# A change to a kernel

A Trainium2 kernel in Tile. Each change is traced through the code before it is run; then its result is given, and at the end why.

## The inputs

From the reference program:

~~~python
D_MODEL = 1024
BATCH = 1
SEQ = 256
DEPTH = 1
HEAD_DIM = 64
NSA_HEADS = 8
NSA_KV_GROUPS = 2
NSA_REP = NSA_HEADS // NSA_KV_GROUPS
CMP_BLOCK = 32
CMP_STRIDE = 16
CMP_HIDDEN = 128
SLC_BLOCK = 64
SLC_TOP = 16
NSA_WINDOW = 512
NSA_QBLOCK = 64
FORCE_SCORE = 1.0e4
DIL_CONFIGS = ((128, 1), (512, 4), (2048, 16))
DIL_GROUPS = 3
DIL_HEADS_PER_GROUP = 4
DIL_HEADS = DIL_GROUPS * DIL_HEADS_PER_GROUP
DIL_QBLOCK = 128
D_FF = 2816
CONV_WIDTH = 3
RMS_EPS = 1e-6
NEG_INF = -1e30
D_IN = (NSA_HEADS * HEAD_DIM + 6 * NSA_KV_GROUPS * HEAD_DIM + 3 * NSA_HEADS
        + 3 * DIL_HEADS * HEAD_DIM + 2 * D_MODEL)
kernel_name = "hybrid_nsa_dilated_gated_merge"
_drawn_inputs = setup_inputs
def setup_inputs(seed: int = 0) -> dict:
    key = jax.random.key(seed)
    ks = jax.random.split(key, 20)
    f = jnp.float32
    dh = HEAD_DIM
    def nrm(k, shape, scale):
        return jax.random.normal(k, shape, f) * scale
    return {
        "x": jax.random.normal(ks[0], (BATCH, SEQ, D_MODEL), f),
        "g_mix": 1.0 + nrm(ks[1], (DEPTH, D_MODEL), 0.01),
        "w_in": nrm(ks[2], (DEPTH, D_MODEL, D_IN), D_MODEL ** -0.5),
        "pe_cmp_k": nrm(ks[3], (DEPTH, CMP_BLOCK, dh), 0.1),
        "w_cmp_k1": nrm(ks[4], (DEPTH, CMP_BLOCK * dh, CMP_HIDDEN), (CMP_BLOCK * dh) ** -0.5),
        "w_cmp_k2": nrm(ks[5], (DEPTH, CMP_HIDDEN, dh), CMP_HIDDEN ** -0.5),
        "pe_cmp_v": nrm(ks[6], (DEPTH, CMP_BLOCK, dh), 0.1),
        "w_cmp_v1": nrm(ks[7], (DEPTH, CMP_BLOCK * dh, CMP_HIDDEN), (CMP_BLOCK * dh) ** -0.5),
        "w_cmp_v2": nrm(ks[8], (DEPTH, CMP_HIDDEN, dh), CMP_HIDDEN ** -0.5),
        "w_proj_nsa": nrm(ks[9], (DEPTH, NSA_HEADS * dh, D_MODEL), (NSA_HEADS * dh) ** -0.5),
        "w_proj_dil": nrm(ks[10], (DEPTH, DIL_HEADS_PER_GROUP * dh, D_MODEL), (DIL_HEADS_PER_GROUP * dh) ** -0.5),
        "w_out": nrm(ks[11], (DEPTH, D_MODEL, D_MODEL), D_MODEL ** -0.5),
        "g_ffn": 1.0 + nrm(ks[12], (DEPTH, D_MODEL), 0.01),
        "w_up": nrm(ks[13], (DEPTH, D_MODEL, 2 * D_FF), D_MODEL ** -0.5),
        "conv_w": nrm(ks[14], (DEPTH, CONV_WIDTH, D_FF), CONV_WIDTH ** -0.5),
        "conv_b": nrm(ks[15], (DEPTH, D_FF), 0.01),
        "w_down": nrm(ks[16], (DEPTH, D_FF, D_MODEL), D_FF ** -0.5),
        "g_final": 1.0 + nrm(ks[17], (D_MODEL,), 0.01),
    }
def setup_inputs(seed=0):
    import zlib
    import numpy as np
    out = dict(_drawn_inputs(seed))
    spreads = {}
    factors = {'g_mix': 8.0,
     'pe_cmp_k': 8.0,
     'pe_cmp_v': 9.743,
     'g_ffn': 30.866,
     'conv_b': 41.613,
     'g_final': 33.064}
    for name, (base, spread) in spreads.items():
        noise = np.random.default_rng([zlib.crc32(name.encode()), seed]).standard_normal(out[name].shape)
        drawn = base * np.exp(spread * noise) if base else spread * noise
        out[name] = __import__('jax').numpy.asarray(drawn.astype(out[name].dtype))
    for name, factor in factors.items():
        out[name] = (out[name] * factor).astype(out[name].dtype)
    return out
~~~

## The kernel

This version passes the check below. Parts that the changes do not touch are left out, as marked.

~~~python
from contextlib import ExitStack
import numpy as np
import concourse.bass as bass
import concourse.bacc as bacc
import concourse.masks as masks
import concourse.tile as tile
from concourse import mybir
from concourse.bass_utils import run_bass_kernel_spmd
F32 = mybir.dt.float32
F32R = mybir.dt.float32r
I32 = mybir.dt.int32
AF = mybir.ActivationFunctionType
OP = mybir.AluOpType
PSUM = bass.MemoryType.PSUM
S = 256
# ... lines 16 to 26 left out
SLOPE_B = [float(s) for s in (2.0 ** (-8.0 * np.arange(1, 13) / 12)).astype(np.float32)]
DIL = [((0, 0), (2, 0)), ((1, 0), (0, 1)), ((2, 1), (1, 1)), ((0, 2), (2, 2)), ((1, 2), (0, 3)), ((2, 3), (1, 3))]
INS = ["x", "g_mix", "w_in", "pe_cmp_k", "w_cmp_k1", "w_cmp_k2", "pe_cmp_v", "w_cmp_v1", "w_cmp_v2",
       "w_proj_nsa", "w_proj_dil", "w_out", "g_ffn", "w_up", "conv_w", "conv_b", "w_down", "g_final"]
def blocks(w):
# ... lines 32 to 39 left out
    for c in (1304, 2072):
        cols = [(c + (4 * g + s) * 64, c + (4 * g + s) * 64 + 64) for pair in DIL for g, s in pair]
# ... lines 42 to 46 left out
    for j in range(NF + LAG):
        if j < NF:
            b += [kc(wu, (c, c + 256)) for c in (j * 256, DFF + j * 256)]
        if j >= LAG:
            b.append(kc(wd[(j - LAG) * 256:(j - LAG + 1) * 256], (0, D)))
    return [m.reshape(128, -1) for m in b]
def small(w):
    def t(v):
        return v.reshape(-1, 128).T
    return np.concatenate([t(w["g_mix"]), t(w["g_ffn"]), t(w["conv_b"]), t(w["conv_w"]), t(w["pe_cmp_k"]),
                           t(w["pe_cmp_v"]), w["w_cmp_k2"][0], w["w_cmp_v2"][0]], axis=1)
class Unit:
    def __init__(self, n, mm, evac=None, split=None, pre=None):
        self.n, self.mm, self.evac, self.split, self.pre = n, mm, evac, split, pre
        self.raw = self.hi = self.lo = None
def build(ctx, tc, a, out):
    nc = tc.nc
    V, A, P, T = nc.vector, nc.scalar, nc.gpsimd, nc.tensor
    const = ctx.enter_context(tc.tile_pool(name="const", bufs=1))
    wraw = ctx.enter_context(tc.tile_pool(name="wraw", bufs=3))
    wsp = ctx.enter_context(tc.tile_pool(name="wsp", bufs=3))
    ps = ctx.enter_context(tc.tile_pool(name="ps", bufs=2, space=PSUM))
    ctx.enter_context(tc.manual_schedule())
    def pd(shape, tag="d"):
        return ps.tile([128] + shape, F32, name="ps_" + tag, tag=tag, bufs=1 if tag == "s" else 2)
    xT = const.tile([128, 8, S], F32, name="xT")
    sm_ = const.tile([128, 264], F32, name="small")
    ident = const.tile([128, 128], F32, name="ident")
    masks.make_identity(nc, ident)
# ... lines 76 to 84 left out
    def split_hi(u, c0=0, c1=None):
        c1 = c1 or u.n
        A.activation(u.hi[:, c0:c1], u.raw[:, c0:c1], AF.Copy)
# ... lines 88 to 110 left out
    def parts(groups, w_stationary=True, start=True, stop=True):
        banks = set()
        for (bank, po, ks) in groups:
            for (wh, wl, xh, xl) in ks:
                for x in (xh, xl):
                    l, r = (wh, x) if w_stationary else (x, wh)
                    T.matmul(po, l, r, start=start and bank not in banks, stop=False, skip_group_check=True)
                    banks.add(bank)
        for (bank, po, ks) in groups:
            for n, (wh, wl, xh, xl) in enumerate(ks):
                l, r = (wl, xh) if w_stationary else (xh, wl)
                T.matmul(po, l, r, start=False, stop=stop and n == len(ks) - 1, skip_group_check=True)
# ... lines 123 to 126 left out
    hTh = const.tile([128, 8, S], F32R, name="hTh")
    hTl = const.tile([128, 8, S], F32R, name="hTl")
# ... lines 129 to 132 left out
    def split_x(kt, g):
        A.activation(hTh[:, kt], xT[:, kt], AF.Copy, scale=g[:, kt:kt + 1])
        V.scalar_tensor_tensor(hTl[:, kt], xT[:, kt], g[:, kt:kt + 1], hTh.bitcast(F32)[:, kt],
                               op0=OP.mult, op1=OP.subtract)
    def mean_sq(acc, tag):
        p = pd([2], tag)
        for t in range(2):
            T.matmul(p[:, t:t + 1], acc[:, t * 128:(t + 1) * 128], inv_d, start=True, stop=True)
        return p
    def rstd_of(p, name):
        rs = const.tile([128, 2], F32, name=name)
        A.activation(rs, p, AF.Identity, bias=epsc)
        P.tensor_tensor(out=rs, in0=rs, in1=nhalf, op=OP.pow)
        return rs
    def rows_of(rs, name, tag):
        p = pd([S], tag)
        for t in range(2):
            T.matmul(p[:, t * 128:(t + 1) * 128], rs[:, t:t + 1].to_broadcast([128, 128]), ident,
                     start=True, stop=True)
        R = const.tile([128, S], F32, name=name)
        A.activation(R, p, AF.Copy)
# ... lines 154 to 156 left out
    st = ExitStack()
    att = st.enter_context(tc.tile_pool(name="att", bufs=1))
    qa = att.tile([128, 4, S], F32, name="qa")
    Vn = att.tile([128, 2, 280], F32, name="Vn")
    qb = att.tile([128, 6, S], F32, name="qb")
    kb = att.tile([128, 6, S], F32, name="kb")
    vb = att.tile([128, 2, 3, 256], F32, name="vb")
    QS = att.tile([128, 8, S], F32R, name="QS")
    KH = att.tile([128, 2, 2, S], F32R, name="KH")
    KL = att.tile([128, 2, S], F32R, name="KL")
    XC = att.tile([128, 4, 520], F32R, name="XC", tag="MB")
    gates = att.tile([128, 2, 24], F32, name="gates")
    oah = att.tile([128, 4, S], F32R, name="oah")
    oal = att.tile([128, 4, S], F32R, name="oal")
    obh = att.tile([128, 2, S], F32R, name="obh")
    obl = att.tile([128, 2, S], F32R, name="obl")
    rt = {}
    def mmT(u, tiles, k, xh, xl, tag="d"):
        p = pd([len(tiles), S], tag)
        wh, wl = w3(u, k)
        parts([(0, p[:, i], [(wh[:, kt, c * 128:c * 128 + 128], wl[:, kt, c * 128:c * 128 + 128], xh[:, kt], xl[:, kt])
                             for kt in range(k)]) for i, c in enumerate(tiles)])
# ... lines 179 to 181 left out
    def mm_chunks(chunks, hooks=()):
        def f(u):
            hk = dict(hooks)
            u.p = pd([2, S])
            wh, wl = w3(u, 8)
            k0 = 0
            for n in chunks:
                for q, (l, r) in enumerate(((wh, hTh), (wl, hTh), (wh, hTl))):
                    for i in range(2):
                        for kt in range(k0, k0 + n):
                            T.matmul(u.p[:, i], l[:, kt, i * 128:i * 128 + 128], r[:, kt],
                                     start=kt == 0 and i == 0 and q == 0, stop=kt == 7 and q == 2,
                                     skip_group_check=True)
# ... lines 195 to 198 left out
    def mm_nat(u, n):
        wh, wl = w3(u, 8)
        if 2 * n <= 512:
            p = pd([2, n])
            u.p = [p[:, 0], p[:, 1]]
        else:
            p = pd([2, 512], "s")
# ... lines 206 to 210 left out
    def ev_cmp(u):
        R = rt["R"]
        t = att.tile([128, 2, 2, 128], F32, name="E", tag="E", bufs=2)
        f = att.tile([128, 4, 256], F32, name="PT", tag="PT", bufs=2)
        for i in range(2):
            p = u.p[:, i].rearrange("p (s two) -> p two s", two=2)
            Rv = R.rearrange("p (s two) -> p two s", two=2)
            for g in range(2):
                for par in range(2):
                    V.tensor_tensor(out=t[par * 64:par * 64 + 64, i, g, :], in0=p[g * 64:g * 64 + 64, par],
                                    in1=Rv[g * 64:g * 64 + 64, par], op=OP.mult)
            for hf in range(2):
                P.tensor_tensor(out=f[:, 2 * i + hf].rearrange("p (c m) -> p c m", m=8),
                                in0=t[:, i].rearrange("p g (c m) -> p (g c) m", m=8),
                                in1=peT[:, None, i * 16 + hf * 8:i * 16 + hf * 8 + 8].to_broadcast([128, 32, 8]),
                                op=OP.add)
        xr["f"] = f
    def split_cmp(i):
        f = xr["f"][:, 2 * i:2 * i + 2]
        hi, lo = XC[:, 2 * i:2 * i + 2, 0:256], XC[:, 2 * i:2 * i + 2, 256:512]
        A.activation(hi, f, AF.Copy)
        P.tensor_sub(lo, f, XC.bitcast(F32)[:, 2 * i:2 * i + 2, 0:256])
    def mm_first(u):
        split_tiles(units[2])
        split_range(units[2], 0, 1120)
        ps_ = [pd([2, S]) for _ in range(2)]
        k0 = 0
        for n in CHUNKS:
            for v in range(2):
# ... lines 240 to 242 left out
                for q, (l, r) in enumerate(((wh, hTh), (wl, hTh), (wh, hTl))):
                    for i in range(2):
                        for kt in range(k0, k0 + n):
                            T.matmul(u.p[:, i], l[:, kt, i * 128:i * 128 + 128], r[:, kt],
                                     start=kt == 0 and i == 0 and q == 0, stop=kt == 7 and q == 2,
                                     skip_group_check=True)
# ... lines 249 to 252 left out
    units.append(Unit(2048, mm_first, ev_cmp))
    def ev_k(dst, lo, n=2, scale=None):
        def f(u):
            if scale is None:
                V.tensor_tensor(out=dst[:, lo:lo + n], in0=u.p, in1=bc(rt["R"], n), op=OP.mult)
            else:
                V.scalar_tensor_tensor(dst[:, lo:lo + n], u.p, scale, bc(rt["R"], n), op0=OP.mult, op1=OP.mult)
# ... lines 260 to 263 left out
    def ev_ka(u):
        k = att.tile([128, 2, S], F32, name="E", tag="E", bufs=2)
        V.tensor_tensor(out=k, in0=u.p, in1=bc(rt["R"], 2), op=OP.mult)
        for g in range(2):
            h = slice(g * 64, g * 64 + 64)
            o = slice(64 - g * 64, 128 - g * 64)
            A.activation(KH[h, g], k[h], AF.Copy)
            V.tensor_sub(KL[h], k[h], KH.bitcast(F32)[h, g])
            A.activation(KH[o, g], k[h], AF.Copy)
    units.append(Unit(2048, lambda u: None, ev_ka))
# ... lines 274 to 277 left out
    def w1_hi(u):
        for i in range(2):
            d, _, r = w1_parts(u, i)
            A.activation(d[:, :, 0], r, AF.Copy)
# ... lines 282 to 285 left out
    def mm_w1(i):
        def f(u):
            if i == 0:
                rt["ph"] = pd([2, 2, 128])
            p = rt["ph"]
            for m in range(16):
# ... lines 292 to 294 left out
                T.matmul(p[0:64, i].rearrange("p h c -> p (h c)"), x, w[:, m % 8], start=m == 0, stop=m == 15,
                         skip_group_check=True)
        return f
    def ev_v(u):
        for t in range(2):
            A.activation(Vn[:, t, :], u.p[t], AF.Copy, scale=rt["rs"][:, t:t + 1])
    def gates_of():
        A.activation(gates, Vn[:, :, 256:280], AF.Exp, scale=-1.0)
        V.tensor_scalar(gates, gates, 1.0, None, op0=OP.add)
        V.reciprocal(gates, gates)
    units.append(Unit(2240, lambda u: mm_nat(u, 280), ev_v))
    def q_parts(i):
        for g in range(2):
            h = slice(g * 64, g * 64 + 64)
            o = slice(64 - g * 64, 128 - g * 64)
            q = slice(g * 4 + 2 * i, g * 4 + 2 * i + 2)
            A.activation(QS[h, q], qa[h, 2 * i:2 * i + 2], AF.Copy)
            V.tensor_sub(QS[o, q], qa[h, 2 * i:2 * i + 2], QS.bitcast(F32)[h, q])
    units.append(Unit(2048, mm_plain, ev_k(qa, 0, scale=-0.125)))
    units.append(Unit(2048, mm_w1(0), split=(w1_hi, w1_lo)))
    units.append(Unit(2048, mm_plain, ev_k(qa, 2, scale=-0.125)))
    units.append(Unit(2048, mm_w1(1), split=(w1_hi, w1_lo)))
    for i in range(3):
        units.append(Unit(2048, mm_plain, ev_k(qb, 2 * i, scale=-0.125)))
    for i in range(3):
        units.append(Unit(2048, mm_plain, ev_k(kb, 2 * i)))
    def ev_vb(i):
        def f(u):
            for t in range(2):
                A.activation(vb[:, t, i, :], u.p[t], AF.Copy, scale=rt["rs"][:, t:t + 1])
        return f
    for i in range(3):
        units.append(Unit(2048, lambda u: mm_nat(u, 256), ev_vb(i)))
    ML = {}
    def ev_ml(i):
        def f(u):
            ab = i // 4
            if i % 4 == 0:
                ML[ab] = att.tile([128, 8, S], F32, name="ML%d" % ab, tag="MA" if ab == 0 else "MB")
            ev_k(ML[ab], 2 * (i % 4))(u)
        return f
    for i in range(8):
        units.append(Unit(2048, mm_plain, ev_ml(i)))
    mixh, mixl = [], []
    def mix_out(i, h):
        if h == 0:
            mixh.append(att.tile([128, 4, S], F32R, name="mixh", tag="E", bufs=2))
            mixl.append(att.tile([128, 4, S], F32R, name="mixl", tag="PT", bufs=2))
        hs = slice(4 * i + 2 * h, 4 * i + 2 * h + 2)
        ho = slice(2 * h, 2 * h + 2)
        m = ML[0][:, hs]
        V.tensor_tensor(out=m, in0=m, in1=ML[1][:, hs], op=OP.add)
        A.activation(mixh[i][:, ho], m, AF.Copy)
        V.tensor_sub(mixl[i][:, ho], m, mixh[i].bitcast(F32)[:, ho])
    def mm_pd(u):
        for h in range(4):
            p = mmT(u, [2 * h, 2 * h + 1], 2, obh, obl, "do"[h % 2])
            mB = ML[1][:, 2 * h:2 * h + 2]
            V.tensor_tensor(out=mB, in0=p, in1=mB, op=OP.mult)
            if h % 2:
                mix_out(0, h // 2)
    def mm_pn(i):
        def f(u):
            for h in range(2):
                p = mmT(u, [2 * h, 2 * h + 1], 4, oah, oal)
                m = ML[0][:, 4 * i + 2 * h:4 * i + 2 * h + 2]
                V.tensor_tensor(out=m, in0=p, in1=m, op=OP.mult)
# ... lines 362 to 364 left out
    units.append(Unit(2048, mm_pn(0)))
    units.append(Unit(2048, mm_pd))
    units.append(Unit(2048, mm_pn(1)))
    def mm_out(u):
        u.p = pd([2, S], "o")
        wh, wl = w3(u, 8)
        for k in range(4):
            for q, (l, r) in enumerate(((wh, mixh), (wl, mixh), (wh, mixl))):
                for i in range(2):
                    for kt in (2 * k, 2 * k + 1):
                        T.matmul(u.p[:, i], l[:, kt, i * 128:i * 128 + 128], r[kt // 4][:, kt % 4],
                                 start=kt == 0 and i == 0 and q == 0, stop=k == 3 and q == 2, skip_group_check=True)
    def ev_out(c):
        def f(u):
            x = xT[:, 2 * c:2 * c + 2]
            V.tensor_tensor(out=x, in0=x, in1=u.p, op=OP.add)
            for k in range(2):
                split_x(2 * c + k, G2)
            if c == 0:
                rt["sqs"] = att.tile([128, 4, 2, S], F32, name="sqs", tag="MA")
            sq = rt["sqs"][:, c]
            P.tensor_tensor(out=sq, in0=x, in1=x, op=OP.mult)
            if c:
                P.tensor_tensor(out=sq, in0=sq, in1=rt["sq"], op=OP.add)
            rt["sq"] = sq
            if c == 3:
                rt["acc2"] = const.tile([128, S], F32, name="acc2")
                P.tensor_tensor(out=rt["acc2"], in0=sq[:, 0], in1=sq[:, 1], op=OP.add)
        return f
    for c in range(4):
        units.append(Unit(2048, mm_out, ev_out(c)))
    ffn = {}
    def ev_u(j):
        def f(u):
            f_ = ffn["pool"]
            U = f_.tile([128, 2, S + 2], F32, name="U", tag="U", bufs=2)
            V.memset(U[:, :, 0:2], 0.0)
            V.tensor_tensor(out=U[:, :, 2:], in0=u.p, in1=bc(rt["R2"], 2), op=OP.mult)
            C = f_.tile([128, 2, S], F32, name="C", tag="C", bufs=2)
            for c in range(2):
                t = 2 * j + c
                A.activation(C[:, c], U[:, c, 2:], AF.Identity, scale=CW(2, t), bias=CB[:, t:t + 1])
            for w in (1, 0):
                for c in range(2):
                    t = 2 * j + c
                    V.scalar_tensor_tensor(C[:, c], U[:, c, w:w + S], CW(w, t), C[:, c], op0=OP.mult, op1=OP.add)
            ffn["C", j] = C
        return f
    def pre_g(j):
        def f(u):
            C = ffn["C", j]
            A.activation(C, C, AF.Gelu_apprx_tanh)
            V.tensor_tensor(out=C, in0=C, in1=bc(rt["R2"], 2), op=OP.mult)
        return f
    def ev_g(j):
        def f(u):
            f_ = ffn["pool"]
            M = f_.tile([128, 2, S], F32, name="M", tag="M", bufs=2)
            V.tensor_tensor(out=M, in0=u.p, in1=ffn["C", j], op=OP.mult)
            ffn["M", j] = M
        return f
    def post_g(j):
        def f():
            f_ = ffn["pool"]
            M = ffn["M", j]
            h = f_.tile([128, 2, S], F32R, name="ah", tag="ah", bufs=4)
            l = f_.tile([128, 2, S], F32R, name="al", tag="al", bufs=4)
            A.activation(h, M, AF.Copy)
# ... lines 433 to 442 left out
    def mm_down(j):
        def f(u):
            if j == 0:
                s2 = pd([2, 512], "s")
                ta = pd([512], "t")
                tb = pd([512], "t")
# ... lines 449 to 465 left out
    for j in range(NF + LAG):
        if j < NF:
            units.append(Unit(2048, mm_up(j, 0), ev_u(j)))
            units.append(Unit(2048, mm_up(j, 1), ev_g(j), pre=pre_g(j)))
        if j >= LAG:
            units.append(downs[j - LAG])
# ... lines 472 to 475 left out
    tabs = {}
# ... lines 477 to 483 left out
    def tables_pool2():
# ... lines 485 to 489 left out
        bi = att.tile([128, 257], I32, name="bi", tag="TB", bufs=2)
        P.iota(bi[:, 0:256], pattern=[[-1, 256]], base=256, channel_multiplier=1)
        P.iota(bi[:, 256:257], pattern=[[0, 1]], base=0, channel_multiplier=1)
        for j in range(4):
            for g in range(2):
                P.tensor_scalar(TC[:, :, j, g, :], cb, SLOPE_A[g * 4 + j], None, op0=OP.mult)
# ... lines 496 to 499 left out
        TA = att.tile([128, 8, 256], F32, name="TA", tag="MA")
        tabs.update(TC=TC, TA=TA, cb=cb, bi=bi)
    def tables_dve():
        M01 = att.tile([128, 2, 16], F32, name="M01")
        V.tensor_scalar(M01, tabs["cb"], 0.0, None, op0=OP.is_ge)
        pi = att.tile([128, 512], I32, name="pi", tag="TB", bufs=2)
        bi = tabs["bi"]
        for i, r in enumerate((4, 16)):
            V.tensor_scalar(pi[:, i * 256:i * 256 + 256], bi[:, 0:256], r - 1, None, op0=OP.bitwise_and)
        V.tensor_scalar(pen[:, 2:4].rearrange("p a b -> p (a b)"), pi, 0.0, BIG, op0=OP.is_gt, op1=OP.mult)
# ... lines 510 to 514 left out
        tabs.update(M01=M01, mg=mg)
# ... lines 516 to 518 left out
    def table(out, slope, kind):
        V.scalar_tensor_tensor(out, base, slope, pen[:, kind], op0=OP.mult, op1=OP.add)
    def nsa_tables(j):
        for h in (j, j + 4):
            table(tabs["TA"][:, h], SLOPE_A[h], 0)
    cmp_ = {}
    def cmp_sum():
        S2 = att.tile([64, 2, 128], F32, name="S2", tag="c1")
        p = rt["ph"][0:64]
        A.activation(S2, p[:, :, 0], AF.Copy)
        V.tensor_tensor(out=S2, in0=p[:, :, 1], in1=S2, op=OP.add)
        cmp_["S2"] = S2
    def cmp_fold():
        cmp_["cm"] = pd([512], "o")
        p = cmp_["cm"][:, 0:64].rearrange("p (i c) -> p i c", i=2)
        for i in range(2):
            T.matmul(p[:, i], cmp_["S2"][:, i], tabs["E2"], start=True, stop=True)
    def cmp_gelu():
        w = att.tile([128, 3, 64], F32, name="gl")
        x, y, e = w[:, 0], w[:, 1], w[:, 2]
        A.activation(x, cmp_["cm"][:, 0:64], AF.Copy)
        V.tensor_tensor(out=y, in0=x, in1=x, op=OP.mult)
        V.tensor_scalar(y, y, 0.044715, 1.0, op0=OP.mult, op1=OP.add)
        V.tensor_tensor(out=y, in0=y, in1=x, op=OP.mult)
        V.tensor_scalar(y, y, -50.0, None, op0=OP.max)
        A.activation(e, y, AF.Exp, scale=-2.0 * float(np.sqrt(2.0 / np.pi)))
        V.tensor_scalar(e, e, 1.0, None, op0=OP.add)
        V.reciprocal(e, e)
        hk = att.tile([128, 32], F32, name="hk")
        hv = att.tile([128, 4, 32], F32, name="hv")
        V.tensor_tensor(out=hk, in0=x[:, 0:32], in1=e[:, 0:32], op=OP.mult)
        V.tensor_tensor(out=hv, in0=x[:, None, 32:64].to_broadcast([128, 4, 32]),
                        in1=e[:, None, 32:64].to_broadcast([128, 4, 32]), op=OP.mult)
        cmp_["hk"], cmp_["hv"] = hk, hv
    def cmp_kv():
        p = cmp_["cm"][:, 64:224]
        for g in range(2):
            T.matmul(p[g * 64:g * 64 + 64, 0:32], w2[:, 0, :], cmp_["hk"], start=True, stop=True)
        T.matmul(p[:, 64:128], cmp_["hv"].rearrange("p r c -> p (r c)"), w2[:, 1, :], start=True, stop=True)
        cmp_["pkv"] = p
    def cmp_kv_ev():
        p = cmp_["pkv"]
        kc = cmp_["kc"]
        for g in range(2):
            V.tensor_copy(kc[g * 64:g * 64 + 64, g * 16:g * 16 + 16], p[g * 64:g * 64 + 64, g * 16:g * 16 + 16])
        vc = att.tile([128, 2, 64], F32, name="vc")
        for g in range(2):
            V.tensor_scalar(vc[:, g, :], p[:, 64:128], tabs["mg"][:, g:g + 1], None, op0=OP.mult)
        cmp_["vc"] = vc
    class Cmp:
        def qk(self):
            p = cmp_["cm"][:, 256:512].rearrange("p (t j c) -> p t j c", t=2, j=4)
            for t in range(2):
                for j in range(4):
                    T.matmul(p[:, t, j], qa[:, j, t * 128:(t + 1) * 128], cmp_["kc"], start=True, stop=True)
            self.p = p
        def sm(self):
            E = att.tile([128, 2, 8, 16], F32, name="Ec", tag="c1")
            st_ = att.tile([128, 3, 2, 8], F32, name="cst")
            mn, dn, f = st_[:, 0], st_[:, 1], st_[:, 2]
            V.tensor_tensor(out=E, in0=self.p.rearrange("p t j (g c) -> p t (j g) c", g=2),
                            in1=tabs["TC"].rearrange("p t j g c -> p t (j g) c"), op=OP.add)
            V.tensor_reduce(out=mn, in_=E, op=OP.min, axis=mybir.AxisListType.X)
            V.tensor_tensor(out=E, in0=E, in1=mn[:, :, :, None].to_broadcast([128, 2, 8, 16]), op=OP.subtract)
            A.activation(E, E, AF.Exp, scale=-1.0)
            self.E, self.dn, self.f = E, dn, f
        def sm2(self):
            E, dn, f = self.E, self.dn, self.f
            for t in range(2):
                V.tensor_tensor(out=E[:, t], in0=E[:, t], in1=tabs["M01"][:, t, None, :].to_broadcast([128, 8, 16]),
                                op=OP.mult)
            V.tensor_reduce(out=dn, in_=E, op=OP.add, axis=mybir.AxisListType.X)
            V.tensor_scalar(dn, dn, 1e-30, None, op0=OP.max)
            V.reciprocal(dn, dn)
            for t in range(2):
                V.tensor_tensor(out=f[:, t].rearrange("p (j g) -> p j g", g=2),
                                in0=dn[:, t].rearrange("p (j g) -> p j g", g=2),
                                in1=gates[:, t].rearrange("p (g j b) -> p j g b", g=2, j=4)[:, :, :, 0], op=OP.mult)
            V.tensor_tensor(out=E, in0=E, in1=f[:, :, :, None].to_broadcast([128, 2, 8, 16]), op=OP.mult)
        def tr(self):
            p = pd([S], "t")
            for t in range(2):
                T.transpose(p[:, t * 128:(t + 1) * 128], self.E[:, t].rearrange("p h c -> p (h c)"), ident)
            self.pt = p
        def te(self):
            pT = att.tile([128, S], F32, name="pcT")
            V.tensor_copy(pT, self.pt)
            cmp_["pT"] = pT
        def pv(self):
            pass
        def fin(self):
# ... lines 610 to 755 stand in the diff
    loaded = 3
    u0, u1 = units[0], units[1]
    def load_to(n):
        nonlocal loaded
        while loaded < min(n, len(units)):
            load_unit(units[loaded])
            loaded += 1
    for u in (u0, u1):
        u.raw = wraw.tile([128, UW], F32, name="raw", tag="raw")
        split_tiles(u)
    wm = att.tile([128, 512], F32, name="PT", tag="PT", bufs=2)
    V.memset(wm, 0.0)
    nc.scalar.dma_start(sm_, a["small"])
    pre = att.tile([128, 1], F32, name="pre")
    A.activation(pre, wm[:, 0:1], AF.Exp)
    pw = pd([512], "t")
    for n in (512, 512):
        T.matmul(pw[:, :n], wm[:, :128], wm[:, :n], start=True, stop=True)
    k0 = 0
    for n in CHUNKS:
        nc.sync.dma_start(xT[:, k0:k0 + n], a["xT"][:, k0:k0 + n])
        for u in (u0, u1):
            load_range(u, k0 * 256, (k0 + n) * 256)
        k0 += n
    kc0 = att.tile([128, 32], F32, name="kc0")
    V.memset(kc0, 0.0)
    cmp_["kc"] = kc0
    for i in range(4):
        V.memset(XC.bitcast(F32)[:, i, 512:520], 0.0)
    E2 = att.tile([64, 32], F32, name="E2")
    V.tensor_tensor(out=E2, in0=ident[0:64, 0:32], in1=ident[0:64, 32:64], op=OP.add)
    tabs["E2"] = E2
    tables_pool1()
    units[2].raw = wraw.tile([128, UW], F32, name="raw", tag="raw")
    for c in (0, 1120):
        load_range(units[2], c, c + 1120)
    sq1 = att.tile([128, 8, S], F32, name="sq1", tag="MA")
    k0 = 0
    for n in CHUNKS:
        for kt in range(k0, k0 + n):
            split_x(kt, G1)
        for u in (u0, u1):
            split_range(u, k0 * 256, (k0 + n) * 256)
        k0 += n
    for c in range(4):
        q = sq1[:, 2 * c:2 * c + 2]
        P.tensor_tensor(out=q, in0=xT[:, 2 * c:2 * c + 2], in1=xT[:, 2 * c:2 * c + 2], op=OP.mult)
        if c:
            P.tensor_tensor(out=q, in0=q, in1=sq1[:, 2 * c - 2:2 * c], op=OP.add)
# ... lines 805 to 813 stand in the diff
    for i, u in enumerate(units):
        load_to(i + LA)
        for it in at(i - 3):
            it.fin()
        for it in at(i - 2):
            it.te()
        for it in at(i - 1):
            it.sm()
        if i == 8:
            cmp_gelu()
        if i != 1:
            lo_of(i + 1)
        for it in at(i - 1):
            it.sm2()
        if i == 4:
            q_parts(0)
        if i == 5:
            gates_of()
        if i == 7:
# ... lines 833 to 840 stand in the diff
        if i == NFIRST:
            st.close()
            ffn["pool"] = ctx.enter_context(tc.tile_pool(name="ffn", bufs=1))
            gf = ffn["pool"].tile([128, D], F32, name="gf")
            nc.scalar.dma_start(gf, bass.AP(tensor=a["g_final"].tensor, offset=a["g_final"].offset,
                                            ap=[[0, 128], [1, D]]))
            X = ffn["pool"].tile([128, 2, D], F32, name="X")
            sq = ffn["pool"].tile([128, 512], F32, name="sq")
        if 24 <= i <= 26:
            hi_of(i + 2)
        u.mm(u)
        if i == 1:
            rt["R"] = rows_of(rt["rs"], "R", "o")
            u0.evac(u0)
        if not 24 <= i <= 26 and i:
            hi_of(i + 2)
        if i == 1:
            u1.evac(u1)
            split_cmp(0)
# ... lines 860 to 866 stand in the diff
        if i == 9:
            q_parts(1)
        if i == NFIRST + 1:
            rt["R2"] = rows_of(rt["rs2"], "R2", "o")
            units[NFIRST].evac(units[NFIRST])
        if post:
            post.pop()()
        if u.pre:
            u.pre(u)
        if u.evac and i not in (0, 1, NFIRST):
            u.evac(u)
        if u.pre:
            post.append(post_g(len([q for q in units[:i] if q.pre])))
        for it in at(i - 2):
            it.pv()
        for it in at(i - 1):
            it.tr()
        for it in at(i):
            it.qk()
        if i == 7:
# ... lines 887 to 894 stand in the diff
            p = pd([512], "o")
            for c in range(4):
                T.transpose(p[:, c * 128:c * 128 + 128], xT[:, 4 * h + c, t * 128:(t + 1) * 128], ident)
            A.activation(X[:, t, h * 512:(h + 1) * 512], p, AF.Copy)
    ss3 = const.tile([128, 5], F32, name="ss3")
    rs3 = const.tile([128, 2], F32, name="rs3")
    nss = 0
    for ch in range(2):
        for t in range(2):
            for j in (NF - 2, NF - 1):
                mm_down_part(downs[j], j, [(t, ch)])
            r = rs3[:, t:t + 1]
            w = 256 if ch and t else 512
            cols = range(ch * 512, ch * 512 + 512, w)
            for c in cols:
                xs = X[:, t, c:c + w]
                V.tensor_tensor(out=xs, in0=xs, in1=ffn["y"][t][ch][:, c % 512:c % 512 + w], op=OP.add)
            for c in cols:
                ss = ss3[:, nss:nss + 1]
                nss += 1
                xs = X[:, t, c:c + w]
                if c == 768:
                    V.tensor_tensor_reduce(out=sq[:, w:2 * w], in0=xs, in1=xs, scale=1.0 / D, scalar=0.0,
                                           op0=OP.mult, op1=OP.add, accum_out=ss)
                else:
                    A.activation(sq[:, :w], xs, AF.Square, scale=1.0 / 32, accum_out=ss)
                P.tensor_tensor(out=r, in0=r if ch else epsc, in1=ss, op=OP.add)
            if ch:
                P.tensor_tensor(out=r, in0=r, in1=nhalf[:, 0:1], op=OP.pow)
            for c in cols:
                xs = X[:, t, c:c + w]
                V.tensor_tensor(out=xs, in0=xs, in1=gf[:, c:c + w], op=OP.mult)
            if ch:
                o = out[0, t * 128:(t + 1) * 128]
                c = 384 if t else 640
                V.tensor_scalar(X[:, t, c:], X[:, t, c:], r, None, op0=OP.mult)
                nc.sync.dma_start(o[:, c:], X[:, t, c:])
                A.activation(X[:, t, :c], X[:, t, :c], AF.Copy, scale=r)
                (nc.scalar if t else nc.sync).dma_start(o[:, :c], X[:, t, :c])
def kernel(**inputs):
    nc = bacc.Bacc("TRN2", target_bir_lowering=False, num_devices=1)
    arrays, aps = {}, {}
    w = {name: np.asarray(inputs[name]) for name in INS}
    laid = {"xT": np.ascontiguousarray(w["x"][0].T.reshape(8, 128, S).transpose(1, 0, 2)),
            "small": np.ascontiguousarray(small(w)),
            "wts": np.concatenate([b.reshape(-1) for b in blocks(w)]),
            "g_final": np.ascontiguousarray(w["g_final"])}
    for name, v in laid.items():
        arrays[f"in_{name}_dram"] = v
        aps[name] = nc.dram_tensor(f"in_{name}_dram", v.shape, mybir.dt.from_np(v.dtype), kind="ExternalInput").ap()
    out = nc.dram_tensor("out_0_dram", (1, S, D), F32, kind="ExternalOutput").ap()
    with tile.TileContext(nc) as tc, ExitStack() as ctx:
        build(ctx, tc, aps, out)
    r = run_bass_kernel_spmd(nc, [arrays], core_ids=[0])
    return r.results[0]["out_0_dram"]
~~~

## The check

Each version is built for the chip and then run in the instruction-level simulator with its race detector on. The run must end, and the outputs must be finite and agree with the reference within bounds. A version can fail by a data race, a semaphore race, a deadlock, NaN or inf, wrong values, a read of memory that it has not written, or a refusal by the build. The simulator fills memory that was never written with NaN and refuses most reads of bytes that still belong to an earlier tile. Tile gives a tile its slot at its first write; tiles of one tag take their slots in the order in which the code first writes them, while other ready work may be reordered; a deadlock over slots is found when the kernel is built.

## Change 1, to the kernel above

~~~diff
--- before.py
+++ after.py
@@ -610,146 +610,163 @@
             pass
     oA, oB = {}, {}
     class Nsa:
-        def __init__(self, j, t):
-            self.j, self.t, self.nk = j, t, 128 * (t + 1)
+        def __init__(self, js, t):
+            self.js, self.t, self.nk = js, t, 128 * (t + 1)
+            self.n = 4 * len(js)
         def qk(self):
-            j, t, nk = self.j, self.t, self.nk
+            js, t, nk = self.js, self.t, self.nk
             self.s = pd([2, 512], "s")
-            o = [self.s[:, g, :2 * nk].rearrange("p (b k) -> p b k", b=2) for g in range(2)]
-            q = [QS[:, g * 4 + j, t * 128:(t + 1) * 128] for g in range(2)]
-            for g in range(2):
-                T.matmul(o[g], q[g], KH[:, g, :, :nk], start=True, stop=False)
-            for g in range(2):
-                h = slice(g * 64, g * 64 + 64)
-                T.matmul(o[g], q[g][h], KL[h, :, :nk], start=False, stop=True)
+            w = 2 * nk
+            for c, j in enumerate(js):
+                o = [self.s[:, g, c * w:c * w + w].rearrange("p (b k) -> p b k", b=2) for g in range(2)]
+                q = [QS[:, g * 4 + j, t * 128:(t + 1) * 128] for g in range(2)]
+                for g in range(2):
+                    T.matmul(o[g], q[g], KH[:, g, :, :nk], start=c == 0, stop=False, skip_group_check=True)
+                for g in range(2):
+                    h = slice(g * 64, g * 64 + 64)
+                    T.matmul(o[g], q[g][h], KL[h, :, :nk], start=False, stop=True, skip_group_check=True)
         def sm(self):
-            j, t, nk = self.j, self.t, self.nk
+            js, t, nk, n = self.js, self.t, self.nk, self.n
             E = att.tile([128, 1024], F32, name="E", tag="E", bufs=2)
-            self.E = E[:, :4 * nk].rearrange("p (a k) -> p a k", a=4)
-            st_ = att.tile([128, 12], F32, name="ast", tag="ast", bufs=2)
-            mn, dn, f = st_[:, 0:4], st_[:, 4:8], st_[:, 8:12]
-            if t == 1 and j:
-                nsa_tables(j)
-            for g in range(2):
-                for b in range(2):
-                    i = 2 * g + b
-                    V.tensor_tensor_reduce(out=self.E[:, i], in0=self.s[:, g, b * nk:(b + 1) * nk],
-                                           in1=tabs["TA"][:, g * 4 + j, 256 - nk:256], scale=1.0, scalar=3e38,
-                                           op0=OP.add, op1=OP.min, accum_out=mn[:, i:i + 1])
-            for i in range(4):
+            self.E = E[:, :n * nk].rearrange("p (a k) -> p a k", a=n)
+            st_ = att.tile([128, 24], F32, name="ast", tag="ast", bufs=2)
+            mn, dn = st_[:, 0:n], st_[:, 8:8 + n]
+            for c, j in enumerate(js):
+                if t == 1:
+                    nsa_tables(j)
+                for g in range(2):
+                    for b in range(2):
+                        i = 4 * c + 2 * g + b
+                        V.tensor_tensor_reduce(out=self.E[:, i],
+                                               in0=self.s[:, g, (2 * c + b) * nk:(2 * c + b + 1) * nk],
+                                               in1=tabs["TA"][:, g * 4 + j, 256 - nk:256], scale=1.0, scalar=3e38,
+                                               op0=OP.add, op1=OP.min, accum_out=mn[:, i:i + 1])
+            for i in range(n):
                 A.activation(self.E[:, i], self.E[:, i], AF.Exp, bias=mn[:, i:i + 1], scale=-1.0,
                              accum_out=dn[:, i:i + 1])
             self.st = st_
         def sm2(self):
-            j, t, nk = self.j, self.t, self.nk
-            dn, f = self.st[:, 4:8], self.st[:, 8:12]
+            js, t, n = self.js, self.t, self.n
+            dn, f = self.st[:, 8:8 + n], self.st[:, 16:16 + n]
             V.tensor_scalar(dn, dn, 1e-30, None, op0=OP.max)
             V.reciprocal(dn, dn)
-            gt = gates[:, t].rearrange("p (g j b) -> p g j b", g=2, j=4)[:, :, j, 1:3]
-            V.tensor_tensor(out=f.rearrange("p (g b) -> p g b", g=2), in0=dn.rearrange("p (g b) -> p g b", g=2),
-                            in1=gt, op=OP.mult)
-            for i in range(4):
+            for c, j in enumerate(js):
+                gt = gates[:, t].rearrange("p (g j b) -> p g j b", g=2, j=4)[:, :, j, 1:3]
+                V.tensor_tensor(out=f[:, 4 * c:4 * c + 4].rearrange("p (g b) -> p g b", g=2),
+                                in0=dn[:, 4 * c:4 * c + 4].rearrange("p (g b) -> p g b", g=2), in1=gt, op=OP.mult)
+            for i in range(n):
                 V.tensor_scalar(self.E[:, i], self.E[:, i], f[:, i:i + 1], None, op0=OP.mult)
         def tr(self):
-            n = self.nk // 128
+            self.sl = [(c, k, b, g) for c in range(len(self.js)) for k in range(self.nk // 128)
+                       for b in range(2) for g in range(2)]
             self.pt = []
-            sl = [(g, b, k) for k in range(n) for b in range(2) for g in range(2)]
-            for q in range(n):
+            for q in range(2):
                 p = pd([4, 128], "t")
-                for i, (g, b, k) in enumerate(sl[4 * q:4 * q + 4]):
-                    T.transpose(p[:, i], self.E[:, 2 * g + b, k * 128:(k + 1) * 128], ident)
+                for i, (c, k, b, g) in enumerate(self.sl[4 * q:4 * q + 4]):
+                    T.transpose(p[:, i], self.E[:, 4 * c + 2 * g + b, k * 128:(k + 1) * 128], ident)
                 self.pt.append(p)
         def te(self):
-            n = self.nk // 128
             self.PT = att.tile([128, 8, 128], F32, name="PT", tag="PT", bufs=2)
-            for q in range(n):
-                if q == 0:
-                    A.activation(self.PT[:, 0:4], self.pt[0], AF.Copy)
-                else:
-                    V.tensor_copy(self.PT[:, 4:8], self.pt[1])
+            A.activation(self.PT[:, 0:4], self.pt[0], AF.Copy)
+            V.tensor_copy(self.PT[:, 4:8], self.pt[1])
         def pv(self):
-            j, t = self.j, self.t
-            if t == 1:
-                oA[j] = pd([S], "o")
-            n = self.nk // 128
-            i = 0
-            for k in range(n):
-                for b in range(2):
-                    for g in range(2):
-                        T.matmul(oA[j][g * 64:g * 64 + 64, t * 128:(t + 1) * 128],
-                                 Vn[:, k, b * 128 + g * 64:b * 128 + g * 64 + 64], self.PT[:, i],
-                                 start=t == 1 and i < 2, stop=False, skip_group_check=True)
-                        i += 1
-            if t == 0 and j:
-                cmp_pv(j)
+            js, t = self.js, self.t
+            first = t == 1 and js[0] % 2 == 0
+            if first:
+                oA[js[0] // 2] = pd([2, S], "o")
+            o = oA[js[0] // 2]
+            for i, (c, k, b, g) in enumerate(self.sl):
+                T.matmul(o[g * 64:g * 64 + 64, js[c] % 2, t * 128:(t + 1) * 128],
+                         Vn[:, k, b * 128 + g * 64:b * 128 + g * 64 + 64], self.PT[:, i],
+                         start=first and i < 2, stop=False, skip_group_check=True)
+            if t == 0:
+                for j in js:
+                    T.matmul(o[:, j % 2], cmp_["vc"][j * 32:j * 32 + 32].rearrange("p g d -> p (g d)"),
+                             cmp_["pT"][j * 32:j * 32 + 32, :], start=False, stop=True, skip_group_check=True,
+                             tile_position=(j * 32, 0))
         def fin(self):
-            if self.t == 0 and self.j:
-                nsa_out(self.j)
-    def cmp_pv(j):
-        T.matmul(oA[j], cmp_["vc"][j * 32:j * 32 + 32].rearrange("p g d -> p (g d)"),
-                 cmp_["pT"][j * 32:j * 32 + 32, :], start=False, stop=True, skip_group_check=True,
-                 tile_position=(j * 32, 0))
-    def nsa_out(j):
-        A.activation(oah[:, j], oA[j], AF.Copy)
-        V.tensor_sub(oal[:, j], oA[j], oah.bitcast(F32)[:, j])
+            if self.t == 0:
+                j = self.js[0]
+                o = oA[j // 2]
+                A.activation(oah[:, j:j + 2], o, AF.Copy)
+                V.tensor_sub(oal[:, j:j + 2], o, oah.bitcast(F32)[:, j:j + 2])
+    GRP = [(0, 1, 2), (2, 0, 1)]
     class Dil:
-        def __init__(self, s, t):
-            self.s, self.t, self.nk = s, t, 128 * (t + 1)
+        def __init__(self, ss, t):
+            self.ss, self.t, self.nk = ss, t, 128 * (t + 1)
         def qk(self):
-            s, t, nk = self.s, self.t, self.nk
-            pf = pd([2, 512], "s")
-            self.ps = pf.rearrange("p b c -> p (b c)")[:, :768].rearrange("p (g k) -> p g k", g=3)[:, :, :nk]
-            for g in (0, 2, 1):
-                i = [(g, s) in pair for pair in DIL].index(True)
-                h = DIL[i].index((g, s)) * 64
-                T.matmul(self.ps[:, g], qb[h:h + 64, i, t * 128:(t + 1) * 128], kb[h:h + 64, i, :nk],
+            ss, t, nk = self.ss, self.t, self.nk
+            pf = pd([2, 512], "s").rearrange("p b c -> p (b c)")
+            self.ps = [pf[:, 0:768].rearrange("p (g k) -> p g k", g=3)[:, :, :nk]]
+            if t == 0:
+                self.ps.append(pf[:, 256:1024].rearrange("p (g k) -> p g k", g=3)[:, :, 128:])
+            todo = []
+            for c, s in enumerate(ss):
+                for q, g in enumerate(GRP[s % 2]):
+                    i = [(g, s) in pair for pair in DIL].index(True)
+                    todo.append((i, DIL[i].index((g, s)), c, q))
+            if t == 0:
+                todo.sort()
+            else:
+                todo = [todo[q] for q in (0, 2, 1)]
+            for i, up, c, q in todo:
+                h = up * 64
+                T.matmul(self.ps[c][:, q], qb[h:h + 64, i, t * 128:(t + 1) * 128], kb[h:h + 64, i, :nk],
                          start=True, stop=True)
         def sm(self):
-            s, t, nk = self.s, self.t, self.nk
+            ss, t, nk = self.ss, self.t, self.nk
             E = att.tile([128, 1024], F32, name="E", tag="E", bufs=2)
-            self.E = E[:, :3 * nk].rearrange("p (g k) -> p g k", g=3)
-            st_ = att.tile([128, 12], F32, name="ast", tag="ast", bufs=2)
-            mn, dn = st_[:, 0:1], st_[:, 4:5]
-            if t == 1:
-                tabs["TB"] = att.tile([128, 3, 256], F32, name="TB", tag="TB", bufs=2)
-                for g in range(3):
-                    table(tabs["TB"][:, g], SLOPE_B[g * 4 + s], g + 1)
-            V.tensor_tensor_reduce(out=self.E, in0=self.ps, in1=tabs["TB"][:, :, 256 - nk:256], scale=1.0,
-                                   scalar=3e38, op0=OP.add, op1=OP.min, accum_out=mn)
-            A.activation(self.E, self.E, AF.Exp, bias=mn, scale=-1.0, accum_out=dn)
-            self.dn = dn
+            self.E = E[:, :3 * len(ss) * nk].rearrange("p (c g k) -> p c g k", c=len(ss), g=3)
+            st_ = att.tile([128, 24], F32, name="ast", tag="ast", bufs=2)
+            self.dn = st_[:, 8:8 + len(ss)]
+            for c, s in enumerate(ss):
+                mn = st_[:, c:c + 1]
+                if t == 1:
+                    tabs["TB", s] = att.tile([128, 3, 256], F32, name="TB", tag="TB", bufs=2)
+                    for q, g in enumerate(GRP[s % 2]):
+                        table(tabs["TB", s][:, q], SLOPE_B[g * 4 + s], g + 1)
+                V.tensor_tensor_reduce(out=self.E[:, c], in0=self.ps[c], in1=tabs["TB", s][:, :, 256 - nk:256],
+                                       scale=1.0, scalar=3e38, op0=OP.add, op1=OP.min, accum_out=mn)
+                A.activation(self.E[:, c], self.E[:, c], AF.Exp, bias=mn, scale=-1.0, accum_out=self.dn[:, c:c + 1])
         def sm2(self):
             dn = self.dn
             V.tensor_scalar(dn, dn, 1e-30, None, op0=OP.max)
             V.reciprocal(dn, dn)
-            V.tensor_scalar(self.E, self.E, dn, None, op0=OP.mult)
+            for c in range(len(self.ss)):
+                V.tensor_scalar(self.E[:, c], self.E[:, c], dn[:, c:c + 1], None, op0=OP.mult)
         def tr(self):
-            n = self.nk // 128
-            self.sl = [(g, k) for k in range(n) for g in range(3)]
+            self.sl = [(c, k, q) for k in range(self.nk // 128) for q in range(3) for c in range(len(self.ss))]
             self.pt = []
-            for i in range(0, len(self.sl), 4):
+            for i in range(0, 6, 4):
                 p = pd([4, 128], "t")
-                for q, (g, k) in enumerate(self.sl[i:i + 4]):
-                    T.transpose(p[:, q], self.E[:, g, k * 128:(k + 1) * 128], ident)
+                for n, (c, k, q) in enumerate(self.sl[i:i + 4]):
+                    T.transpose(p[:, n], self.E[:, c, q, k * 128:(k + 1) * 128], ident)
                 self.pt.append(p)
         def te(self):
             self.PT = att.tile([128, 8, 128], F32, name="PT", tag="PT", bufs=2)
-            n = len(self.sl)
-            A.activation(self.PT[:, 0:min(4, n)], self.pt[0][:, :min(4, n)], AF.Copy)
-            if n > 4:
-                V.tensor_copy(self.PT[:, 4:n], self.pt[1][:, :n - 4])
+            A.activation(self.PT[:, 0:4], self.pt[0], AF.Copy)
+            V.tensor_copy(self.PT[:, 4:6], self.pt[1][:, :2])
         def pv(self):
-            s, t = self.s, self.t
-            if s % 2 == 0 and t == 1:
-                oB[s // 2] = pd([S], "o")
-            o = oB[s // 2]
-            h = slice((s % 2) * 64, (s % 2) * 64 + 64)
-            for i, (g, k) in enumerate(self.sl):
-                T.matmul(o[h, t * 128:(t + 1) * 128], vb[:, k, g, s * 64:s * 64 + 64], self.PT[:, i],
-                         start=i == 0, stop=i == len(self.sl) - 1, skip_group_check=True)
+            ss, t = self.ss, self.t
+            mine = {s: [(self.PT[:, i], k, GRP[s % 2][q]) for i, (c, k, q) in enumerate(self.sl) if ss[c] == s]
+                    for s in ss}
+            if t == 1:
+                if ss[0] % 2 == 0:
+                    oB["held"] = mine
+                    return
+                mine = {**oB["held"], **mine}
+                oB[ss[0] // 2] = pd([S], "o")
+            o = oB[ss[0] // 2]
+            n = 3 * (t + 1)
+            for i in range(n):
+                for s, sl in mine.items():
+                    pt, k, g = sl[i]
+                    h = slice((s % 2) * 64, (s % 2) * 64 + 64)
+                    T.matmul(o[h, t * 128:(t + 1) * 128], vb[:, k, g, s * 64:s * 64 + 64], pt,
+                             start=i == 0, stop=i == n - 1, skip_group_check=True)
         def fin(self):
-            if self.s % 2 and self.t == 0:
-                j = self.s // 2
+            if self.t == 0:
+                j = self.ss[0] // 2
                 A.activation(obh[:, j], oB[j], AF.Copy)
                 V.tensor_sub(obl[:, j], oB[j], obh.bitcast(F32)[:, j])
     LA = 5
@@ -805,9 +822,9 @@
     rt["acc1"] = sq1[:, 0]
     P.tensor_tensor(out=rt["acc1"], in0=sq1[:, 6], in1=sq1[:, 7], op=OP.add)
     items = {9: [Cmp()]}
-    seq = [Nsa(j, t) for j in range(4) for t in (1, 0)] + [Dil(s, t) for s in range(4) for t in (1, 0)]
+    seq = [c(h, t) for c in (Nsa, Dil) for q in (0, 2) for h, t in (((q,), 1), ((q + 1,), 1), ((q, q + 1), 0))]
     for n, it in enumerate(seq):
-        items.setdefault(6 + n, []).append(it)
+        items.setdefault(10 + n, []).append(it)
     def at(i):
         return items.get(i, [])
     post = []
@@ -833,8 +850,6 @@
             cmp_sum()
         if i == 9:
             cmp_kv_ev()
-        if i == 12:
-            nsa_out(0)
         if i in (23, 24):
             m = ML[i - 23]
             A.activation(m, m, AF.Sigmoid)
@@ -860,7 +875,6 @@
             split_cmp(1)
         if i == 4:
             tables_pool2()
-            nsa_tables(0)
         if i == 8:
             tables_dve()
             tables_pool3()
@@ -887,8 +901,6 @@
             cmp_fold()
         if i == 8:
             cmp_kv()
-        if i == 11:
-            cmp_pv(0)
         if i - NFIRST in (4, 5, 6, 9):
             q = min(i - NFIRST - 4, 3)
             t, h = q // 2, q % 2
~~~

### Trace

1. Hunks.
- Hunk 1, `Nsa`: an item takes a list `js`. At t=0 two heads share the "s" tile, `E`, `ast` (24 wide) and `PT`. `oA` becomes one `[2, S]` tile of tag "o" per pair. `cmp_pv` and `nsa_out` fold into `pv` and `fin`. `nsa_tables(j)` runs for every j at t=1.
- Hunk 1, `Dil`: a list `ss`, slot order `GRP`, a second score view at t=0, one "TB" tile per s, and a `pv` deferred through `oB["held"]`.
- Hunk 2: 12 items, placed at iterations 10..21.
- Hunks 3 to 5: remove `nsa_out(0)`, `nsa_tables(0)` and `cmp_pv(0)`.

2. Schedule. Nsa: 10 (0,t1), 11 (1,t1), 12 ((0,1),t0), 13 (2,t1), 14 (3,t1), 15 ((2,3),t0). Dil takes 16..21 in the same pattern. An item at n runs qk at n, sm/sm2/tr at n+1, te/pv at n+2 and fin at n+3.
Units: 0 cmp, 1 ka, 2 v, 3..6 qa/w1, 7..9 qb, 10..12 kb, 13..15 vb, 16..23 ml, 24 `mm_pn(0)`, 25 `mm_pd`.
- `QS` heads 0,1 are written at i==4 and heads 2,3 at i==9, before qk at 10.
- `kb` is complete at 12 and `vb` at 15, before Dil qk at 16 and pv at 18 or later.
- `cmp_["pT"]` is written at 11 (`te` of the item at 9) and `vc` at 9. The first use is at 14.
- `gates` is written at 5.
- The last Dil fin falls at 24, ahead of `mm_pd` at 25. The old last item was also at 6+15=21.

3. Removed blocks. `nsa_tables(0)` now runs in sm at 11. `TA` (tag "MA") is named at i==4 and first written at 11. `sq1`, the earlier holder of "MA", is consumed by the early norm. The last `TA` read is sm of item 15, at the top of iteration 16; `ML[0]` is first written in the evac later in 16. At t=0, heads j and j+4 read tables made at 11, 12 (pair 0,1) or 14, 15 (pair 2,3). Each read follows its write on VectorE.

4. Nsa.qk at t=0. `s` is `[2,512]` fp32, so g selects a 2 KiB bank. w=256: c=0 fills columns 0:256 and c=1 fills 256:512. Does `start=c == 0` suffice? The Trainium skill page "PSUM — Partial Sum Buffer" states that a first matmul clears the bits of the whole bank on the quadrants written, and that later groups in disjoint columns then overwrite. c=0 writes 128 partitions, so all four quadrants are cleared. c=1's `KH` matmul overwrites and its `KL` matmul adds. At t=1, w=512 is exactly one bank.
The two `KL` matmuls use rows 0:64 and 64:128, which are different row tiles, but they go to banks g=0 and g=1.

5. Nsa sm to te. n=8 at t=0: `E` uses 8×128=1024 columns. At t=1 it uses 4×256=1024. `mn` is 0:8, `dn` 8:16 and `f` 16:24, all inside 24. `in0` at (2c+b)·128 matches the qk layout. `sl` has 8 entries in both cases (1·2·2·2 and 2·1·2·2), so both "t" tiles are fully written before `te`.

6. Nsa.pv bits. `oA[0]` is 512 fp32, one bank, made at iteration 12. For i=0,1 (g=0,1) `start` clears quadrants 0-1 and 2-3 and writes columns 128:256. Item 11 (head 1) writes 384:512 on clear bits: overwrite, then add. Item 12 writes 0:128 and 256:384 the same way. No other start touches this bank. The values accumulate correctly in program order.

7. The folded cmp matmuls. At iteration 14, `for j in js:` issues two matmuls back to back:
- j=0: `vc[0:32]`, `pT[0:32]`, `tile_position=(0, 0)`, output `o[:, 0]`, columns 0:256, 128 partitions.
- j=1: `vc[32:64]`, `tile_position=(32, 0)`, output `o[:, 1]`, columns 256:512, 128 partitions.

Are these one bank? `pd([2, S], "o")` is 2×256×4 = 2048 bytes, a single bank, and both matmuls cover all four quadrants. Their row tiles are 0 and 32, both 32 rows high. The PSUM page states that different row tiles may not access one bank at the same time, that software must synchronise them, and that a collision was measured for such a pair. The Trainium skill page "TensorE: Matmul & The Clock Gate" states that matmuls in distinct row groups run concurrently, starting a few nanoseconds apart.

Does anything separate the two? They are neighbours in one loop with no instruction between them. Their columns are disjoint, so no data dependence links them, and Tile gives two TensorE instructions queue order only. In the old code `oA[j]` was its own tile and `cmp_pv(j)` was a single row-tiled write into it. The new pair is a same-bank write from two row tiles. It recurs at iteration 17 with tiles 64 and 96 into `oA[1]`.

8. Slots of "o" (2). `cm` is last read by Cmp.sm at 10.
- `oA[0]`: first write at 12, fin at 15.
- `oA[1]`: first write at 15, fin at 18.
- `oB[0]`: first write at 19, fin at 21.
- `oB[1]`: first write at 22, fin at 24.

At most two are live, and each fin precedes the pv that needs the slot. PSUM shapes keep their bank counts.

9. Dil.qk banks. At t=1 slots 0,1 lie in bank 0 and slot 2 in bank 1. The halves `up` per slot are s=0: (0,0,1); s=1: (0,1,1); s=2: (1,1,0); s=3: (0,1,1), from (2,3) up 0, (0,3) up 1, (1,3) up 1.
- s=1 issues q0 (rows 0:64, bank 0), q2 (rows 64:128, bank 1), q1 (rows 64:128, bank 0). Adjacent pairs differ in bank or share a row tile. q0 and q1 share bank 0 from different rows, with q2 between them.
- At t=0, c=0 sits at columns 0, 256, 512 and c=1 at 384, 640, 896. For ss=(0,1) the sorted order is (bank 0, up 0), (bank 1, up 1), (0, 0), (1, 1), (0, 0), (1, 1), so each bank sees one row tile.
- For ss=(2,3) bank 0 gets up 1 (s=2 q0), up 1 (s=2 q1) and up 0 (s=3 q0). This is a mix, separated by bank 1 writes.

Each matmul has start and stop, and a start clears bits, not data. These spots are a possible, later repeat of step 7.

10. Dil tables and held PT. "TB" has 2 slots. TB0 is written at 17, TB1 at 18, both are read at 19, then TB2 at 20 and TB3 at 21. `bi` and `pi` finish at 8. For "PT" (2 slots): PT16 is written at 18 and held, PT17 is written at 19, and both are read by pv at 19. PT18 is written at 20, after both are released. PT19 and PT20 follow the same pattern, and `mixl` comes at 25. The pv matmuls use K=128 with column halves by s%2. The t=0 start clears bits only after the t=1 group has ended. The table slot q and the `vb` group both go through `GRP`, so the indices agree.

11. Weighing. Slots, shapes, bit handling and write-before-read all close. The first fault met is step 7: two adjacent matmuls from row tiles 0 and 32 into one bank at iteration 14, on every schedule, with no printed line ordering them. The Dil mixes of step 9 come later and are less sure. The forecast is a PSUM bank conflict reported as a data race.

Verdict before the run: it fails with a data race (chance of passing: 27 in 100).

### Result

The version failed with a data race.

~~~text
PsumBankConflict: PSUM bank conflict (core 0): PE WRITE(ps_o_1057) and the earlier PE WRITE(ps_o_1057) both use PSUM bank 5, partitions 0-31, and nothing orders them: the earlier instruction is PE instruction #746 and engine PE is only synchronized with PE instructions through #685. PSUM collision: two Tensor Engine matmuls from different row tiles (stationary operands at SBUF partitions 0 and 32, tiling mode 32x128) write the same PSUM bank quadrant (partitions 0-127 and 0-127) without ordering. The PE array runs different row tiles of one tiling mode concurrently; on trn2 this is NRT error 1004 (PSUM_COLLISION) at 4 or more fp32 columns per matmul and silently wrong sums at 1-2 columns.
Prior Instruction I-1285 :  PE Matmult out=[dt.float32@ps_o_1057_set:[[512, 128], [1, 256]]] in=[dt.float32@pcT_889_set:[[256, 32], [1, 256]], dt.float32@vc_740_set:[[128, 32], [1, 128]]] start_tensor_calc=False stop_tensor_calc=True tile_size=(32, 128) tile_position=(0, 0) 
Current Instruction I-1286 :  PE Matmult out=[dt.float32@ps_o_1057_set+256:[[512, 128], [1, 256]]] in=[dt.float32@pcT_889_set+8192:[[256, 32], [1, 256]], dt.float32@vc_740_set+4096:[[128, 32], [1, 128]]] start_tensor_calc=False stop_tensor_calc=True tile_size=(32, 128) tile_position=(32, 0)  update:S[PE_49]+=10
~~~

## Trying a fix

Step 7 found it: I-1285 and I-1286 are the cmp matmuls for heads 0 and 1, row tiles 0 and 32, bank 5. They need an intervening PE wait. `Dil` at t=1, s odd, makes the same slip: slot 0 up 0, slot 1 up 1, both bank 0.

~~~diff
--- before.py
+++ after.py
@@ -679,10 +679,10 @@
                 T.matmul(o[g * 64:g * 64 + 64, js[c] % 2, t * 128:(t + 1) * 128],
                          Vn[:, k, b * 128 + g * 64:b * 128 + g * 64 + 64], self.PT[:, i],
-                         start=first and i < 2, stop=False, skip_group_check=True)
-            if t == 0:
-                for j in js:
-                    T.matmul(o[:, j % 2], cmp_["vc"][j * 32:j * 32 + 32].rearrange("p g d -> p (g d)"),
-                             cmp_["pT"][j * 32:j * 32 + 32, :], start=False, stop=True, skip_group_check=True,
-                             tile_position=(j * 32, 0))
+                         start=first and i < 2, stop=c == 1 and b == 1, skip_group_check=True)
+            if not first:
+                j = js[0]
+                T.matmul(o[:, j % 2], cmp_["vc"][j * 32:j * 32 + 32].rearrange("p g d -> p (g d)"),
+                         cmp_["pT"][j * 32:j * 32 + 32, :], start=False, stop=True, skip_group_check=True,
+                         tile_position=(j * 32, 0))
         def fin(self):
             if self.t == 0:
@@ -698,7 +698,8 @@
             ss, t, nk = self.ss, self.t, self.nk
             pf = pd([2, 512], "s").rearrange("p b c -> p (b c)")
-            self.ps = [pf[:, 0:768].rearrange("p (g k) -> p g k", g=3)[:, :, :nk]]
-            if t == 0:
-                self.ps.append(pf[:, 256:1024].rearrange("p (g k) -> p g k", g=3)[:, :, 128:])
+            self.ps = [pf[:, 0:768].rearrange("p (g k) -> p g k", g=3)[:, :, :nk],
+                       pf[:, 256:1024].rearrange("p (g k) -> p g k", g=3)[:, :, 256 - nk:]]
+            if t == 1:
+                self.ps = self.ps[ss[0] % 2:]
             todo = []
             for c, s in enumerate(ss):
~~~

Head 1's cmp matmul moves to iteration 13, before `tr` of the pair. Head 0's stays at 14, behind pv matmuls that wait for `PT`, copied from those transposes; #685 fits the last of them. Each odd t=1 `Dil` item now keeps bank 0 to up 0 and bank 1 to up 1. No space is added. The risk is later pair terms accumulating after the early cmp's stop, or a further hidden conflict; the unchanged bits should make the sums right. Chance of passing: 84 in 100.

The patched version passed the check.

The run confirms the patch as a whole, which was not run on a chip. It cures the fault with waits already present. It gives up part of the fold: the odd head's cmp matmul leaves the pair's t=0 item. "They need an intervening PE wait" is too narrow, since a bank per row tile would also do. The `Dil` view and the new `stop` condition were not tested alone, so neither is proven necessary.

## Why change 1 failed

The deciding rule is in the message and in the Trainium skill page "PSUM — Partial Sum Buffer", which agree: different row tiles of one tiling mode must not write one bank quadrant at once, and software has to separate them.

A chip would be harmed: at 256 fp32 columns that page gives error 1004 for such a pair.

The trace in hindsight. Step 7 decided it, with the right pair, tile and cause.

Step 9 is false in "s=2: (1,1,0)": `DIL` gives (0,2) up 0, (1,2) up 0, (2,2) up 1, so (0,0,1). Its ss=(2,3) claim "This is a mix" falls with it: bank 0 gets up 0 three times, bank 1 up 1 three times.

Step 9's odd-`s` mix at t=1 (rows 0:64 and 64:128 into bank 0) stands in the failing version and is likely a second conflict, at iterations 17 and 20; no run reported it. The patched version does not have it.

Left-out lines underlie step 3 (`sq1` consumed early) and step 10 (`bi`, `pi` finishing at 8).

To carry over. When a change packs several heads into one PSUM tile, list per bank the row tile of every matmul that writes it; writes from different row tiles of one tiling mode into one bank quadrant need separate banks, an explicit drain or a wait that orders them, which may be one already in the code, even at disjoint columns.
